# A change to a kernel

A Trainium2 kernel in Tile. Each change is traced through the code before it is run; then its result is given, and at the end why.

## The inputs

From the reference program:

~~~python
D_MODEL = 2048
BATCH = 1
SEQ = 256
DEPTH = 1
HEAD_DIM = 128
GRID_W = 64
Q_BLOCK = 128
A_Q_HEADS = 8
A_KV_HEADS = 2
A_GROUP = A_Q_HEADS // A_KV_HEADS
B_HEADS = 8
WIN_ROWS_MAX = 8
WIN_COLS = 16
A_WIDTH = A_Q_HEADS * HEAD_DIM
B_WIDTH = B_HEADS * HEAD_DIM
MIX_WIDTH = A_WIDTH + B_WIDTH
A_KV_WIDTH = A_KV_HEADS * HEAD_DIM
IN_WIDTH = A_WIDTH + 2 * A_KV_WIDTH + 3 * B_WIDTH
D_FF = 4 * D_MODEL
PLE_DIM = 256
ROPE_THETA = 10000.0
ROPE_AXIS_DIM = HEAD_DIM // 2
NORM_EPS = 1e-6
CTX_LEN = 256
D_CONV = D_MODEL // 2
CONV_WIDTH = 31
CONV_PAD = (CONV_WIDTH - 1) // 2
D_HGRN = D_MODEL // 2
HGRN_HEAD_DIM = 128
HGRN_HEADS = D_HGRN // HGRN_HEAD_DIM
HGRN_CHUNK = 64
D_FF_2 = 4 * D_MODEL
N_MOD = 6
EPS = 1e-6
D_IN = 5 * D_HGRN + 2 * D_CONV + 2 * D_MODEL
_drawn_inputs = setup_inputs
def setup_inputs(seed=0):
    out = dict(first_inputs(seed))
    for name, value in second_inputs(seed + 1).items():
        if name != "x":
            out[name + "_2"] = value
    return out
def setup_inputs(seed=0):
    import zlib
    import numpy as np
    out = dict(_drawn_inputs(seed))
    spreads = {}
    factors = {'q_norm': 3.73,
     'k_norm': 3.203,
     'pre_ple_norm': 5.635,
     'ctx_2': 8.0,
     'c_ctx_2': 8.0,
     'b_mod_2': 3.637,
     'norm_pre_mix_2': 5.952,
     'norm_post_mix_2': 7.9,
     'norm_pre_mlp_2': 6.643,
     'norm_post_mlp_2': 7.849,
     'conv_dw_b_2': 64.0,
     'conv_ln_g_2': 64.0,
     'conv_ln_b_2': 200.0,
     'hgrn_lb_logits_2': 8.0,
     'hgrn_norm_g_2': 8.0}
    for name, (base, spread) in spreads.items():
        noise = np.random.default_rng([zlib.crc32(name.encode()), seed]).standard_normal(out[name].shape)
        drawn = base * np.exp(spread * noise) if base else spread * noise
        out[name] = __import__('jax').numpy.asarray(drawn.astype(out[name].dtype))
    for name, factor in factors.items():
        out[name] = (out[name] * factor).astype(out[name].dtype)
    return out
~~~

## The kernel

This version passes the check below. Parts that the changes do not touch are left out, as marked.

~~~python
import math
from collections import deque
from contextlib import ExitStack
import numpy as np
import concourse.bacc as bacc
import concourse.bass as bass
import concourse.tile as tile
from concourse import bass_utils, mybir
from concourse._compat import with_exitstack
F32 = mybir.dt.float32
F32R = mybir.dt.float32r
U8 = mybir.dt.uint8
AF = mybir.ActivationFunctionType
ALU = mybir.AluOpType
AX = mybir.AxisListType
P = 128
T = 256
D = 2048
KT = D // P
FF = 8192
NB = 512
HD = 128
EPS = 1e-6
SCALE = 1.0 / math.sqrt(HD)
NEG = -1.0e30
GRID_W = 64
CONV_W = 31
LOOK_DMA = 6
LOOK_SPLIT = 3
CREDIT = 1.4
VEC_A = 16
VEC_M = 102
VEC_C = 14
COLS = {}
def _col_layout():
    off = 0
    for name, n in (
        ("pre_mix_norm", 16), ("pre_mlp_norm", 16), ("pre_ple_norm", 16),
        ("norm_pre_mix_2", 16), ("norm_pre_mlp_2", 16), ("norm_post_mix_2", 16), ("norm_post_mlp_2", 16), ("c_2", 16), ("c_ctx_2", 16),
        ("b_mod_2", 96), ("conv_dw_b_2", 8), ("conv_ln_g_2", 8), ("conv_ln_b_2", 8),
        ("hgrn_norm_g_2", 8), ("hgrn_lb_logits_2", 32), ("conv_dw_w_2", 8 * CONV_W),
    ):
        COLS[name] = (off, n)
        off += n
    return off
NCOLS = _col_layout()
class Lhs:
    def __init__(self):
        self.parts, self.ready = {}, set()
    def put(self, k0, hi, lo):
        for i in range(hi.shape[1]):
            self.parts[k0 + i] = (hi[:, i], lo[:, i])
    def __getitem__(self, kt):
        return self.parts[kt]
class Unit:
    def __init__(self, mode, w, lhs, evac=None, kts=None, first=True, last=True, ps=None, pre=None,
                 half=None, tail=False):
        self.mode, self.w, self.lhs, self.evac = mode, w, lhs, evac
        self.kts = list(kts) if kts is not None else list(range(w.shape[0] // P))
        self.first, self.last, self.pre, self.half, self.tail = first, last, pre, half, tail
        self.ps = ps if ps is not None else {}
@with_exitstack
def tile_two_blocks(ctx: ExitStack, tc: tile.TileContext, a: dict):
    nc = tc.nc
    PS = bass.MemoryType.PSUM
    pool = lambda n, b, **kw: ctx.enter_context(tc.tile_pool(name=n, bufs=b, **kw))
    cp = pool("cp", 1)
    big = pool("big", 6)
    mid = pool("mid", 2)
# ... lines 70 to 74 left out
    rawp = pool("rawp", 6)
    hip = pool("hip", 4)
# ... lines 77 to 79 left out
    ctx.enter_context(tc.manual_schedule())
    act, dve, pool_e, pe = nc.scalar, nc.vector, nc.gpsimd, nc.tensor
    cnt = [0]
    def nm(s):
        cnt[0] += 1
        return f"{s}_{cnt[0]}"
    def slot(dt=F32):
        return big.tile([P, 4096], dt, tag="big", name=nm("big"))
    def slot8(dt=F32):
        return mid.tile([P, 2048], dt, tag="mid", name=nm("mid"))
    def t4(dt=F32):
        return tmp.tile([P, 1024], dt, tag="tmp", name=nm("tmp"))
    def t2():
        return t2p.tile([P, 512], F32, tag="t2", name=nm("t2"))
    def st(n):
        return stp.tile([P, 16], F32, tag="st", name=nm("st"))[:, 0:n]
    def bank():
        return msp.tile([P, 512], F32, tag="ms", name=nm("ms"))
    def lhs16(lhs):
        h, l = slot(F32R), slot(F32R)
        lhs.put(0, h.rearrange("p (k t) -> p k t", t=T), l.rearrange("p (k t) -> p k t", t=T))
        return lhs
    def lhs_pair(lhs, k0, t):
        s = t.rearrange("p (a k t) -> p a k t", a=2, t=T)
        lhs.put(k0, s[:, 0], s[:, 1])
        return s[:, 0], s[:, 1]
    def stt(out, in0, scalar, in1, op0=ALU.mult, op1=ALU.add):
        dve.scalar_tensor_tensor(out, in0, scalar, in1, op0=op0, op1=op1)
    def tt(out, in0, in1, op):
        dve.tensor_tensor(out=out, in0=in0, in1=in1, op=op)
    def ts(out, in0, s1, s2=None, op0=ALU.mult, op1=None):
        if op1 is None:
            dve.tensor_scalar(out, in0, s1, None, op0=op0)
        else:
            dve.tensor_scalar(out, in0, s1, s2, op0=op0, op1=op1)
    def actf(out, in_, func, **kw):
        act.activation(out=out, in_=in_, func=func, **kw)
    def f32(ap):
        return ap.bitcast(F32)
    cols = cp.tile([P, NCOLS], F32, name="cols")
    ident = cp.tile([P, P], F32, name="ident")
    ones = cp.tile([P, P], F32, name="ones")
    hmask = cp.tile([P, 14, 64], U8, name="hmask")
    nhalf = cp.tile([P, 1], F32, name="nhalf")
    modc = cp.tile([P, 128], F32, name="modc")
    silc = cp.tile([P, 32], F32, name="silc")
    lbt = cp.tile([P, 32], F32, name="lbt")
    sblk = cp.tile([P, 64], F32, name="sblk")
    def col(name, i=None):
        o, n = COLS[name]
        return cols[:, o:o + n] if i is None else cols[:, o + i:o + i + 1]
    lanes = {"a": deque(), "b": deque(), "c": deque()}
    credit = [0.0]
    def run_lane(k):
        q = lanes[k]
        if not q:
            return False
        try:
            credit[0] -= next(q[0]) or 0.0
        except StopIteration:
            q.popleft()
            return run_lane(k)
        return True
    def tick():
        credit[0] = max(min(credit[0] + CREDIT, CREDIT), -1.5)
        run_lane("a")
        for k in ("c", "b"):
            if credit[0] > 0:
                run_lane(k)
        n = 3 if len(vops) > 6 else 2
        while vops and n and (credit[0] > 0 or len(vops) > 4):
            vops.popleft()()
            credit[0] -= 0.67
            n -= 1
    def flush(ks="acb"):
        while any(run_lane(k) for k in ks):
            pass
    def need(lhs, kt):
        while kt not in lhs.ready:
            assert any(run_lane(k) for k in "acb"), "operand never made"
    def rms_pow(out, ss, n):
        tmpv = st(out.shape[1])
        ts(tmpv, ss, 1.0 / n, EPS, ALU.mult, ALU.add)
        pool_e.tensor_tensor(out=out, in0=tmpv, in1=nhalf.to_broadcast([P, out.shape[1]]), op=ALU.pow)
    def split_into(lhs, kt, src):
        hi, lo = lhs[kt]
        actf(hi, src, AF.Copy)
        tt(lo, src, f32(hi), ALU.subtract)
    def tr_block(src, b, lhs, s1, b1=None):
        for pr in range(2):
            pb = bank().rearrange("p (j t) -> p j t", j=2)
            for j in range(2):
                kt = 4 * b + 2 * pr + j
                for h in range(2):
                    pe.transpose(pb[:, j, h * P:(h + 1) * P], src[:, h, kt * P:(kt + 1) * P], ident)
            for j in range(2):
                kt = 4 * b + 2 * pr + j
                hi, lo = lhs[kt]
                if b1 is None:
                    actf(hi, pb[:, j], AF.Copy, scale=s1[:, kt:kt + 1])
                    stt(lo, pb[:, j], s1[:, kt:kt + 1], f32(hi), ALU.mult, ALU.subtract)
                else:
                    actf(hi, pb[:, j], AF.Identity, scale=s1[:, kt:kt + 1], bias=b1[:, kt:kt + 1])
                    y = t2()[:, 0:T]
                    if j == 0:
                        ts(y, pb[:, j], s1[:, kt:kt + 1], b1[:, kt:kt + 1], ALU.mult, ALU.add)
                    else:
                        actf(y, pb[:, j], AF.Identity, scale=s1[:, kt:kt + 1], bias=b1[:, kt:kt + 1])
                    tt(lo, y, f32(hi), ALU.subtract)
                lhs.ready.add(kt)
    nsl = lambda w, c0: w[:, c0:c0 + NB]
    subs = []
    def add(u):
        for i in range(0, len(u.kts), 2):
            subs.append((u, i, min(2, len(u.kts) - i)))
    raws, his, los = {}, {}, {}
    def emit_dma(i):
        u, k0, n = subs[i]
        raw = rawp.tile([P, 2, NB], F32, tag="raw", name=nm("raw"))
        r0 = u.kts[k0] * P
        nc.sync.dma_start(out=raw[:, 0:n], in_=u.w[r0:r0 + n * P, :].rearrange("(k p) n -> p k n", p=P))
        raws[i] = raw
    def emit_split(i):
        u, k0, n = subs[i]
        raw = raws.pop(i)
        hi = hip.tile([P, 2, NB], F32R, tag="whi", name=nm("whi"))
        lo = lop.tile([P, 2, NB], F32R, tag="wlo", name=nm("wlo"))
        actf(hi[:, 0:n], raw[:, 0:n], AF.Copy)
        tt(lo[:, 0:n], raw[:, 0:n], f32(hi[:, 0:n]), ALU.subtract)
        his[i], los[i] = hi, lo
    def emit_vec(i):
        u, k0, n = subs[i]
        u.evac(u, raws.pop(i), k0, n)
    def emit_mm(i):
        u, k0, n = subs[i]
        if k0 == 0:
            if u.pre is not None:
                u.pre()
            if u.first:
                u.ps["t"] = accp.tile([P, 1024], F32, tag="acc", name=nm("acc"))
        ps = u.ps["t"]
        held.append((his.pop(i), los.pop(i), [u.kts[k0 + j] for j in range(n)]))
        done = k0 + n == len(u.kts)
        tail = u.tail and k0 + 4 >= len(u.kts)
        if u.mode == "nat":
            for s in range(2):
                if s == 0:
                    nat_mm(u, ps, held[-1:], s)
                elif not tail:
                    nat_mm(u, ps, held, s)
                elif done:
                    u.half(ps, 0)
                    nat_mm(u, ps, held, s)
        else:
            hi, lo, kts = held[0]
            for j, kt in enumerate(kts):
                need(u.lhs, kt)
                xh, xl = u.lhs[kt]
                first, last = u.first and kt == u.kts[0], u.last and kt == u.kts[-1]
                for b in range(4):
                    o = ps[:, b * T:(b + 1) * T]
                    sl = slice(b * P, (b + 1) * P)
                    pe.matmul(o, lhsT=hi[:, j, sl], rhs=xh, start=first and b % 2 == 0, stop=False)
                    pe.matmul(o, lhsT=hi[:, j, sl], rhs=xl, start=False, stop=False)
                    pe.matmul(o, lhsT=lo[:, j, sl], rhs=xh, start=False, stop=last and b % 2 == 1)
        if not tail or done:
            held.clear()
        if done:
            credit[0] -= 1.2
            if u.half is not None:
                if not tail:
                    u.half(ps, 0)
                u.half(ps, 1)
            elif u.evac is not None:
                u.evac(ps)
    held = []
    def nat_mm(u, ps, parts, s):
        o = ps[:, s * NB:(s + 1) * NB]
        sl = slice(s * P, (s + 1) * P)
        for hi, lo, kts in parts:
            for j, kt in enumerate(kts):
                need(u.lhs, kt)
                xh, xl = u.lhs[kt]
                first, last = u.first and kt == u.kts[0], u.last and kt == u.kts[-1]
                pe.matmul(o, lhsT=xh[:, sl], rhs=hi[:, j], start=first, stop=False)
                pe.matmul(o, lhsT=xh[:, sl], rhs=lo[:, j], start=False, stop=False)
                pe.matmul(o, lhsT=xl[:, sl], rhs=hi[:, j], start=False, stop=last)
    rows = lambda ap: ap.rearrange("(s p) d -> p s d", p=P)
    H = {"x": slot().rearrange("p (s d) -> p s d", s=2), "dram": a["x"][0]}
    h, xin = H["x"], rows(a["x"][0])
    def spill():
        H["dram"] = drp.tile([T, D], F32, name=nm("xs"))
        pool_e.dma_start(out=rows(H["dram"]), in_=H["x"])
    def reload():
        H["x"] = slot().rearrange("p (s d) -> p s d", s=2)
        pool_e.dma_start(out=H["x"], in_=rows(H["dram"]))
    nc.sync.dma_start(out=ident, in_=a["ident"])
    nc.scalar.dma_start(out=cols, in_=a["cols"])
    def load_x(b):
        nc.sync.dma_start(out=h[:, :, b * NB:(b + 1) * NB], in_=xin[:, :, b * NB:(b + 1) * NB])
    dve.memset(ones, 1.0)
    dve.memset(nhalf, -0.5)
    lhs_in = lhs16(Lhs())
    def rowtile(dst, src, n):
        pool_e.dma_start(out=dst, in_=src.rearrange("(o n) -> o n", o=1).to_broadcast([P, n]))
    rstd0 = cp.tile([P, 2], F32, name="rstd0")
    rstd1 = cp.tile([P, 2], F32, name="rstd1")
    att = slot()
    qaT = att[:, 0:2048].rearrange("p (h t) -> p h t", h=8)
    kaT = att[:, 2048:2560].rearrange("p (h t) -> p h t", h=2)
    va = att[:, 2560:3072].rearrange("p (s c) -> p s c", s=2)
    tabs = att[:, 3072:4096].rearrange("p (k s d) -> p k s d", k=4, s=2)
    def start_task():
        ss = st(8)
        for b in range(4):
            tr_block(h, b, lhs_in, col("pre_mix_norm"))
            yield 0.0
        for b in range(4):
            for s in range(2):
                actf(t2(), h[:, s, b * NB:(b + 1) * NB], AF.Square, accum_out=ss[:, s * 4 + b:s * 4 + b + 1])
            if b == 1:
                yield 0.0
        s2 = st(2)
        dve.tensor_reduce(out=s2, in_=ss.rearrange("p (s b) -> p s b", s=2), axis=AX.X, op=ALU.add)
        rms_pow(rstd0, s2, D)
        yield 0.0
    def prep_task():
        for _ in range(8):
            yield 0.0
        silu_c()
        yield 0.1
        lg = col("hgrn_lb_logits_2").rearrange("p (d l h) -> p d l h", d=2, l=2)
        mx, e0, e1 = st(16), st(16), st(16)
        v = lambda x: x.rearrange("p (d h) -> p d h", d=2)
        tt(v(mx), lg[:, :, 0], lg[:, :, 1], ALU.max)
        tt(v(e0), lg[:, :, 0], v(mx), ALU.subtract)
        tt(v(e1), lg[:, :, 1], v(mx), ALU.subtract)
        actf(e0, e0, AF.Exp)
        actf(e1, e1, AF.Exp)
        tt(e1, e1, e0, ALU.add)
        dve.reciprocal(out=e1, in_=e1)
        tt(lbt[:, 0:16], e0, e1, ALU.mult)
        ts(lbt[:, 16:32], lbt[:, 0:16], -1.0, 1.0, ALU.mult, ALU.add)
        yield 0.6
        hm = t4()[:, 0:896].rearrange("p (l t) -> p l t", l=14)
        pool_e.dma_start(out=hm, in_=a["hmask"])
        for _ in range(4):
            yield 0.0
        dve.tensor_copy(hmask, hm)
        yield 1.0
        cs = t2().rearrange("p (k s d) -> p k s d", k=2, s=2)
        pool_e.dma_start(out=cs, in_=a["rope"])
        gq = t2()
        pool_e.dma_start(out=gq, in_=a["qkn"].rearrange("(o k) d -> o (k d)", o=1).to_broadcast([P, 512]))
        gq = gq.rearrange("p (k o d) -> p k o d", k=4, o=1)
        for _ in range(4):
            yield 0.0
        for k in range(4):
            tt(tabs[:, k], cs[:, k % 2], gq[:, k].to_broadcast([P, 2, HD]), ALU.mult)
        S["tabs"] = True
        yield 1.5
    lanes["a"].append(start_task())
    lanes["b"].append(prep_task())
    mixT = lhs16(Lhs())
    def ev_scaled(dst, ps, rstd):
        for s in range(2):
            actf(dst[:, s], ps[:, s * NB:(s + 1) * NB], AF.Copy, scale=rstd[:, s:s + 1])
    def norm_rope_task(nat, c0, nh, tab, dstT, key):
        x = nat[:, :, c0:c0 + nh * HD].rearrange("p s (h d) -> p s h d", d=HD)
        rot = t4().rearrange("p (s c) -> p s c", s=2)[:, :, 0:nh * HD].rearrange("p s (h d) -> p s h d", d=HD)
        tt(rot, x, x, ALU.mult)
        ss, rs = st(2 * nh), st(2 * nh)
        dve.tensor_reduce(out=ss.rearrange("p (s h) -> p s h", s=2), in_=rot, axis=AX.X, op=ALU.add)
        rms_pow(rs, ss, HD)
        yield 2.4
        rsb = rs.rearrange("p (s h o) -> p s h o", s=2, o=1)
        while "tabs" not in S:
            yield 0.0
        for s in range(2):
            tt(x[:, s], x[:, s], rsb[:, s].to_broadcast([P, nh, HD]), ALU.mult)
        yield 1.2
        cg, sg = tabs[:, tab], tabs[:, tab + 1]
        for s in range(2):
            xv = x[:, s].rearrange("p h (r i d) -> p h r i d", r=2, i=2)
            rv = rot[:, s].rearrange("p h (r i d) -> p h r i d", r=2, i=2)
            sv = sg[:, s].rearrange("p (o r i d) -> p o r i d", o=1, r=2, i=2)
            for i in range(2):
                tt(rv[:, :, :, i], xv[:, :, :, 1 - i], sv[:, :, :, i].to_broadcast([P, nh, 2, 32]), ALU.mult)
        yield 1.4
        for s in range(2):
            tt(x[:, s], x[:, s], cg[:, s:s + 1].to_broadcast([P, nh, HD]), ALU.mult)
            tt(x[:, s], x[:, s], rot[:, s], ALU.add)
        yield 2.4
        yield from tr_heads(nat, c0, nh, dstT, key)
    def tr_heads(nat, c0, nh, dstT, key):
        yield 0.0
        for p0 in range(0, nh, 2):
            pb = bank().rearrange("p (j t) -> p j t", j=2)
            for j in range(2):
                for s in range(2):
                    c = c0 + (p0 + j) * HD
                    pe.transpose(pb[:, j, s * P:(s + 1) * P], nat[:, s, c:c + HD], ident)
            actf(dstT[:, p0:p0 + 2], pb, AF.Copy)
            if p0 + 2 >= nh:
                S[key] = True
            yield 0.0
    def heads_task(hs, keys):
        n = len(hs)
        pt, ptT = {}, {}
        while any(k not in S for k in keys):
            yield 0.0
        for i in range(n + 2):
            if i >= 2:
                kt, _, _, v, _ = hs[i - 2]
                po = bank()[:, 0:T]
                w = ptT.pop(i - 2)
                for ks in range(2):
                    pe.matmul(po, lhsT=v[:, ks], rhs=w[:, ks], start=ks == 0, stop=ks == 1)
                split_into(mixT, kt, po)
                mixT.ready.add(kt)
            if 1 <= i <= n:
                w = pt.pop(i - 1)
                pb = bank().rearrange("p (k t) -> p k t", k=2)
                for ks in range(2):
                    for s in range(2):
                        pe.transpose(pb[:, ks, s * P:(s + 1) * P], w[:, s, ks * P:(ks + 1) * P], ident)
                wT = t2().rearrange("p (k t) -> p k t", k=2)
                actf(wT, pb, AF.Copy)
                ptT[i - 1] = wT
            if i < n:
                kt, qT, kT, v, bias = hs[i]
                pb = bank().rearrange("p (s k) -> p s k", s=2)
                for s in range(2):
                    pe.matmul(pb[:, s], lhsT=qT[:, s * P:(s + 1) * P], rhs=kT, start=True, stop=True)
                w = t2().rearrange("p (s k) -> p s k", s=2)
                src, sc = pb, SCALE
                if bias is not None:
                    row = lambda z: z.rearrange("p s (r c) -> p (s r) c", c=GRID_W)
                    stt(row(w), row(pb), SCALE, row(bias)[:, :, ::-1], ALU.mult, ALU.add)
                    src, sc = w, 1.0
                mx, sm = st(2), st(2)
                dve.tensor_reduce(out=mx, in_=src, axis=AX.X, op=ALU.max)
                ts(mx, mx, -sc)
                for s in range(2):
                    actf(w[:, s], src[:, s], AF.Exp, scale=sc, bias=mx[:, s:s + 1], accum_out=sm[:, s:s + 1])
                dve.reciprocal(out=sm, in_=sm)
                for s in range(2):
                    ts(w[:, s], w[:, s], sm[:, s:s + 1])
                pt[i] = w
            yield 1.5 if bias is None else 2.1
        S["heads", hs[0][0]] = True
    nats = {}
    def ev_qa(u):
        def f(ps):
            nat = t4().rearrange("p (s c) -> p s c", s=2)
            ev_scaled(nat, ps, rstd0)
            lanes["c"].append(norm_rope_task(nat, 0, 4, 0, qaT[:, 4 * u:4 * u + 4], ("q", u)))
        return f
    def ev_kva(ps):
        nat = t4().rearrange("p (s c) -> p s c", s=2)
        ev_scaled(nat, ps, rstd0)
        dve.tensor_copy(va, nat[:, :, 256:512])
        lanes["c"].append(norm_rope_task(nat, 0, 2, 2, kaT, "ka"))
        lanes["b"].append(heads_task([(i, qaT[:, i], kaT[:, i // 4], va[:, :, (i // 4) * HD:(i // 4 + 1) * HD], None)
                                      for i in range(8)], [("q", 0), ("q", 1), "ka"]))
    grp = {}
    def ev_b(g, which):
        def f(ps):
            if which == 0:
                while g == 1 and ("heads", 0) not in S:
                    assert run_lane("c") or run_lane("b")
                s = slot()
                grp[g] = dict(q=s[:, 0:1024].rearrange("p (h t) -> p h t", h=4),
                              k=s[:, 1024:2048].rearrange("p (h t) -> p h t", h=4),
                              v=s[:, 2048:3072].rearrange("p (s c) -> p s c", s=2),
                              m=s[:, 3072:3584].rearrange("p (s k) -> p s k", s=2))
                b8 = slot8()
                grp[g]["b"] = b8.rearrange("p (h s k) -> p h s k", h=4, s=2)
                t = a["bias_flip"]
                bv = b8.rearrange("p (h s r c) -> p h s r c", h=4, s=2, r=4)
                for hh in range(4):
                    for s in range(2):
                        for rl in range(2):
                            src = bass.AP(t.tensor, t.offset + (4 * g + hh) * 465 + (7 - 2 * s - rl) * 31 + 15 - 63,
                                          [[1, 64], [31, 4], [1, 64]])
                            pool_e.dma_start(out=bv[rl * 64:rl * 64 + 64, hh, s], in_=src)
                pool_e.dma_start(out=grp[g]["m"], in_=a["wmask"])
            gd = grp[g]
            if which == 2:
                ev_scaled(gd["v"], ps, rstd0)
                for hh in range(4):
                    tt(gd["b"][:, hh], gd["b"][:, hh], gd["m"], ALU.add)
                lanes["b"].append(heads_task([(8 + 4 * g + i, gd["q"][:, i], gd["k"][:, i],
                                               gd["v"][:, :, i * HD:(i + 1) * HD], gd["b"][:, i]) for i in range(4)],
                                             [(g, 0), (g, 1)]))
                return
            nat = t4().rearrange("p (s c) -> p s c", s=2)
            ev_scaled(nat, ps, rstd0)
            lanes["c"].append(tr_heads(nat, 0, 4, gd["q" if which == 0 else "k"], (g, which)))
        return f
    w_o = a["w_o"][0]
    S = {}
    def new_mix():
        S["mix"] = slot().rearrange("p (s d) -> p s d", s=2)
        S["ss"] = st(8)
    def sq_gain(nb, s, src, after):
        actf(t2(), src, AF.Square, accum_out=S["ss"][:, s * 4 + nb:s * 4 + nb + 1])
        tt(S["blk"][nb][:, s], src, S["gain", nb], ALU.mult)
        if after is not None:
            after(s)
    def set_blocks(mix, last=None):
        S["blk"] = [mix[:, :, nb * NB:(nb + 1) * NB] for nb in range(4)]
        if last is not None:
            S["blk"][3] = last
    def ev_mix(nb, after=None):
        def f(ps, s):
            if nb == 0 and s == 0:
                new_mix()
                set_blocks(S["mix"])
            sq_gain(nb, s, ps[:, s * NB:(s + 1) * NB], after)
        return f
    def resid_rs(s, scale=None):
        s1, rs = st(1), st(1)
        dve.tensor_reduce(out=s1, in_=S["ss"][:, s * 4:s * 4 + 4], axis=AX.X, op=ALU.add)
        if scale is not None:
            q = st(1)
            tt(q, scale[:, s:s + 1], scale[:, s:s + 1], ALU.mult)
            tt(s1, s1, q, ALU.mult)
            tt(s1, s1, q, ALU.mult)
        rms_pow(rs, s1, D)
        if scale is not None:
            tt(rs, rs, q, ALU.mult)
        return rs
    def upd(rs, b, s, dst=None):
        x = H["x"][:, s, b * NB:(b + 1) * NB]
        stt(x if dst is None else dst, S["blk"][b][:, s], rs, x, ALU.mult, ALU.add)
    def after_resid(lhs, gcol, rstd_out, scale=None):
        def f(s):
            rs = resid_rs(s, scale)
            if s == 0:
                for b in range(4):
                    upd(rs, b, s)
            else:
                lhs16(lhs)
                upd(rs, 0, s)
                upd(rs, 1, s)
                lanes["a"].append(task(rs))
        def task(rs):
# ... lines 528 to 530 left out
            for b in range(4):
                tr_block(x, b, lhs, gcol)
                if b < 2:
                    upd(rs, b + 2, 1)
# ... lines 535 to 541 left out
        return f
    def after_mod(lhs, sc0, sh0, dst, gname, ahead=None, lane="a"):
        ss, rs2 = st(8), st(2)
        def sums(s, b):
            sl = slice(b * NB, (b + 1) * NB)
            actf(t2(), H["x"][:, s, sl], AF.Square, accum_out=ss[:, s * 4 + b:s * 4 + b + 1])
        def rstd(s):
            s1 = st(1)
            dve.tensor_reduce(out=s1, in_=ss[:, s * 4:s * 4 + 4], axis=AX.X, op=ALU.add)
            rms_pow(rs2[:, s:s + 1], s1, D)
        def scale(s, b):
            sl = slice(b * NB, (b + 1) * NB)
            ts(S["mix"][:, s, sl], H["x"][:, s, sl], rs2[:, s:s + 1])
        def f(s):
            if s == 0 and ahead is not None:
                ahead()
            rs = resid_rs(s)
            if s == 0:
                for b in range(4):
                    upd(rs, b, s)
            else:
                lhs16(lhs)
                lanes[lane].append(task(rs))
        def task(rs):
# ... lines 566 to 574 left out
            for b in range(4):
                scale(0, b)
            rstd(1)
            scale(1, 0)
            yield 2.2
            for b in range(4):
                if b < 3:
                    scale(1, b + 1)
                tr_block(S["mix"], b, lhs, dst, modc[:, sh0:sh0 + 16])
                yield 2.4
            spill()
            yield 0.0
        return f
    def load_row(src, nb):
        t = t2()
        rowtile(t, src[nb * NB:(nb + 1) * NB], NB)
        S["gain", nb] = t
    u_lhs = Lhs()
    psA, psB = {}, {}
    def mlp(w_up, w_dn, lhs, pre_last, after):
        chunks = {}
        dl = [Lhs() for _ in range(4)]
        def ev_up(c, u):
            def f(ps):
                if u == 0:
                    chunks[c] = lhs_pair(dl[c // 2], 8 * (c % 2), slot(F32R))
                hi, lo = (z[:, 4 * u:4 * u + 4] for z in chunks[c])
                r = t4()
                actf(r, ps, AF.Relu)
                actf(r, r, AF.Square)
                rv = r.rearrange("p (k t) -> p k t", t=T)
                actf(hi, rv, AF.Copy)
                tt(lo, rv, f32(hi), ALU.subtract)
                k0 = 8 * (c % 2) + 4 * u
                dl[c // 2].ready.update(range(k0, k0 + 4))
            return f
        def ev_dn(d, nb):
            def f(ps):
                if d == 0 and nb == 0:
                    new_mix()
                pv = ps.rearrange("p (s c) -> p s c", s=2)
                dst = S["mix"][:, :, nb * NB:(nb + 1) * NB]
                if d == 0:
                    actf(dst, pv, AF.Copy)
                else:
                    tt(dst, dst, pv, ALU.add)
            return f
        def ev_last(nb):
            def f(ps, s):
                if nb == 3 and s == 0:
                    set_blocks(S["mix"], t4().rearrange("p (s c) -> p s c", s=2))
                elif nb == 0 and s == 0:
                    set_blocks(S["mix"])
                dst = S["mix"][:, s, nb * NB:(nb + 1) * NB]
                tt(dst, dst, ps[:, s * NB:(s + 1) * NB], ALU.add)
                sq_gain(nb, s, dst, after if nb == 3 else None)
            return f
        def up(c):
            return [Unit("T", nsl(w_up, c * 1024 + u * NB), lhs, ev_up(c, u))
                    for u in range(2)]
        def down(d):
            wd = w_dn[d * 2048:(d + 1) * 2048, :]
            if d < 3:
                return [Unit("nat", nsl(wd, nb * NB), dl[d], ev_dn(d, nb)) for nb in range(4)]
            return [Unit("nat", nsl(wd, nb * NB), dl[d], pre=pre_last(nb), half=ev_last(nb), tail=nb == 3)
                    for nb in range(4)]
# ... lines 641 to 644 left out
    def ev_vec(blk, with_ctx, st_):
        def f(u, raw, k0, n):
            def op(j, kt, c):
                def g():
                    if kt == 0 and c == 0:
                        st_["acc"] = vap.tile([P, 1024], F32, tag="vacc", name=nm("vacc")).rearrange(
                            "p (c n) -> p c n", c=2)
                    acc = st_["acc"][:, c]
                    sc = silc[:, c * 16 + kt:c * 16 + kt + 1]
                    if kt == 0:
                        ts(acc, raw[:, j], sc)
                    else:
                        stt(acc, raw[:, j], sc, acc, ALU.mult, ALU.add)
                    if kt == 15 and c == int(with_ctx):
                        lanes["a"].append(finish_vec(blk, with_ctx, st_["acc"]))
# ... lines 660 to 667 left out
        for _ in range(3):
            yield 0.0
        pb = bank()
# ... lines 671 to 681 left out
    def gate_row_task(c0, nb):
        dg = t2()
        for j in range(4):
            ts(dg[:, j * P:(j + 1) * P], ident, modc[:, c0 + nb * 4 + j:c0 + nb * 4 + j + 1])
        S["gain", nb] = t2()
        yield 0.5
        yield 0.0
        pb = bank()
        for j in range(4):
            pe.matmul(pb[:, j * P:(j + 1) * P], lhsT=ones, rhs=dg[:, j * P:(j + 1) * P], start=True, stop=True)
        actf(S["gain", nb], pb, AF.Copy)
        yield 0.0
# ... lines 694 to 700 left out
    def add_mixed(units, n):
        steps = [(u, i, min(2, len(u.kts) - i)) for u in units for i in range(0, len(u.kts), 2)]
        done = 0
        for k, step in enumerate(steps):
            subs.append(step)
            while done < n * (k + 1) // len(steps):
                subs.append(vec_all.pop(0))
                done += 1
    def silu_c():
        cc = cols[:, COLS["c_2"][0]:COLS["c_2"][0] + 32]
        actf(silc, cc, AF.Sigmoid)
        tt(silc, silc, cc, ALU.mult)
# ... lines 713 to 731 left out
    rstd2 = cp.tile([P, 2], F32, name="rstd2")
    def before_ple(nb):
        def f():
            load_row(a["post_mlp_norm"][0], nb)
            if nb == 0:
                reload()
                lanes["b"].append(p_task())
        return f
    def before_gate(nb):
        def f():
            load_row(a["post_ple_norm"][0], nb)
            if nb == 0:
                lanes["b"].append(ctx_task())
        return f
# ... lines 746 to 752 left out
    E = {}
    def p_task():
        pn = t2().rearrange("p (s c) -> p s c", s=2)
        pool_e.dma_start(out=pn, in_=a["p"][0, 0].rearrange("(s p) c -> p s c", p=P))
        for _ in range(5):
# ... lines 758 to 760 left out
        pb = bank().rearrange("p (k t) -> p k t", k=2)
# ... lines 762 to 767 left out
    def ev_proj(nb):
        def f(ps):
            if nb == 0:
                E["e"] = slot().rearrange("p (s d) -> p s d", s=2)
            actf(E["e"][:, :, nb * NB:(nb + 1) * NB], ps.rearrange("p (s c) -> p s c", s=2), AF.Copy)
        return f
# ... lines 774 to 799 left out
    def mk_scale(dst, sc0, gname):
        stt(dst, modc[:, sc0:sc0 + 16], 1.0, col(gname), ALU.add, ALU.mult)
    def norm_mod_task(src, xn, lhs, s1, b1):
        ss, rs = st(8), st(2)
        for b in range(4):
# ... lines 805 to 817 left out
        for _ in range(3):
# ... lines 819 to 822 left out
    def ctx_task():
        cn = slot().rearrange("p (s d) -> p s d", s=2)
        pool_e.dma_start(out=cn, in_=a["ctx_2"][0].rearrange("(s p) d -> p s d", p=P))
        mk_scale(s_m, 16, "norm_pre_mix_2")
        mk_scale(s_c, 48, "norm_pre_mix_2")
        for _ in range(14):
            yield 0.0
        lhs16(c_lhs)
        yield from norm_mod_task(cn, cn, c_lhs, s_c, modc[:, 32:48])
        reload()
        S["ctx"] = True
    w2 = a["w_in_2"][0]
    S0 = {}
    C = {}
    def lb_col(d, hd):
        return lbt[:, d * 8 + hd:d * 8 + hd + 1], lbt[:, 16 + d * 8 + hd:16 + d * 8 + hd + 1]
    def forget(f, ps, d, g):
        actf(f, ps, AF.Sigmoid)
        for i in range(4):
            lb, omlb = lb_col(d, 4 * g + i)
            fi = f[:, i * T:(i + 1) * T]
            ts(fi, fi, omlb, lb, ALU.mult, ALU.add)
    def ctx_state_task(g, d, f):
        f3 = f.rearrange("p (h t) -> p h t", t=T)
        pr = t4()
# ... lines 848 to 867 left out
        pb = bank()
# ... lines 869 to 877 left out
    def ev_ctx(g, which):
        def f(ps):
            if which == 0:
                C[g] = t4().rearrange("p (s c) -> p s c", s=2)
                actf(C[g], ps.rearrange("p (s c) -> p s c", s=2), AF.Copy)
                return
            ft = t4()
            forget(ft, ps, which - 1, g)
            lanes["b"].append(ctx_state_task(g, which - 1, ft))
        return f
    ctx_units = [Unit("nat" if k == 0 else "T", nsl(w2, 1024 * k + NB * g), c_lhs, ev_ctx(g, k))
                 for g in range(2) for k in range(3)]
    def ctx_first():
        while "ctx" not in S:
            assert run_lane("b")
# ... lines 893 to 895 left out
    V = {}
    def cwt(b, j):
        o = COLS["conv_dw_w_2"][0] + b * CONV_W + j
        return cols[:, o:o + 1]
    def ev_cg(g):
        def f(ps):
            V["sig"] = t4()
            actf(V["sig"], ps, AF.Sigmoid)
        return f
# ... lines 905 to 919 left out
    def conv_h_task():
        co, pad = V["co"], V["pad"]
        for j in range(CONV_W):
            for b in range(4):
                o = co[:, b].rearrange("p (r c) -> p r c", c=64)
                src = pad[:, b, :, j:j + 64]
                if j == 0:
                    ts(o, src, cwt(b, j), col("conv_dw_b_2", b), ALU.mult, ALU.add)
                else:
                    stt(o, src, cwt(b, j), o, ALU.mult, ALU.add)
            yield 1.6
# ... lines 931 to 967 left out
        pr = bank()[:, 0:T]
# ... lines 969 to 989 left out
    R = {}
# ... lines 991 to 1011 left out
    def hgrn_task(g):
# ... lines 1013 to 1020 left out
        on = [f[:, 1, 512 * s:512 * s + 512].rearrange("p (h c) -> p h c", h=4) for s in range(2)]
# ... lines 1022 to 1045 left out
        while m < 128:
            nb_ = 64 // m
            pss = []
            for d in range(2):
                pb = bank()
                pbv = pb.rearrange("p (s h t) -> p s h t", s=2, h=4)
                K_, Q_ = (Kf, Qf) if d == 0 else (Kb, Qb)
                for s in range(2):
                    for i in range(4):
                        sl = slice(s * P, (s + 1) * P)
                        rhs = Q_[:, i, sl].rearrange("p (j o m) -> p j o m", o=2, m=m)[:, :, 1 - d]
                        pe.matmul(pbv[:, s, i].rearrange("p (j m) -> p j m", m=m), lhsT=K_[:, i, sl], rhs=rhs,
                                  start=True, stop=True)
                pss.append(pb)
            yield 0.0
# ... lines 1061 to 1082 left out
        for d in range(2):
            pb = bank().rearrange("p (h t) -> p h t", h=4)
            K_, Q_ = (Kf, Qf) if d == 0 else (Kb, Qb)
            ss_, tt_ = (slice(0, P), slice(P, T)) if d == 0 else (slice(P, T), slice(0, P))
            for i in range(4):
                pe.matmul(pb[:, i], lhsT=K_[:, i, ss_], rhs=Q_[:, i, tt_], start=True, stop=True)
            actf(xx[:, d], pb, AF.Copy)
        yield 0.0
        tt(Qf[:, :, P:T], Qf[:, :, P:T], cur[:, 0:4, 0:1].to_broadcast([P, 4, P]), ALU.mult)
# ... lines 1092 to 1094 left out
        for s in range(2):
            po = bank().rearrange("p (h c) -> p h c", h=4)
            for i in range(4):
                hh = 4 * g + i
                vs = slice(i * P, (i + 1) * P)
                sl = slice(s * P, (s + 1) * P)
                pe.matmul(po[:, i], lhsT=sc[:, s, i], rhs=v[:, s, vs], start=True, stop=False)
                pe.matmul(po[:, i], lhsT=xx[:, 1 - s, i], rhs=v[:, 1 - s, vs], start=False, stop=False)
                pe.matmul(po[:, i], lhsT=Qf[:, i, sl], rhs=s0[:, 0, hh], start=False, stop=False)
                pe.matmul(po[:, i], lhsT=Qb[:, i, sl], rhs=s0[:, 1, hh], start=False, stop=True)
            yield 0.0
            ss, rs = st(4), st(4)
            jk = t2().rearrange("p (h c) -> p h c", h=4)
            for i in range(4):
                actf(jk[:, i], po[:, i], AF.Square, accum_out=ss[:, i:i + 1])
            rms_pow(rs, ss, HD)
            for i in range(4):
                stt(on[s][:, i], po[:, i], rs[:, i:i + 1], r["g"][:, s, i], ALU.mult, ALU.mult)
            yield 1.0
        hh, hl = lhs_pair(hg_T, 4 * g, slot8(F32R))
        for s in range(2):
            pb = bank().rearrange("p (h t) -> p h t", h=4)
            for i in range(4):
                pe.transpose(pb[:, i], on[s][:, i], ident)
            for i in range(4):
                kt = 4 * g + i
                gc = col("hgrn_norm_g_2", kt)
                hi, lo = (z[:, i, s * P:(s + 1) * P] for z in (hh, hl))
                actf(hi, pb[:, i], AF.Copy, scale=gc)
                stt(lo, pb[:, i], gc, f32(hi), ALU.mult, ALU.subtract)
                if s == 1:
                    hg_T.ready.add(kt)
            yield 1.0
    col0 = dict(i=0, f=1024, b=2048, q=3072, g=4096)
    b2 = []
    def hg_units(g):
        return [Unit("nat" if k in "ig" else "T", nsl(w2, col0[k] + NB * g), x_lhs, ev_hg(g, k)) for k in "ifbgq"]
    def conv_units(g):
        return [Unit("T", nsl(w2, 6144 + NB * g), x_lhs, ev_cg(g)), Unit("T", nsl(w2, 5120 + NB * g), x_lhs, ev_cv(g))]
    b2 += conv_units(0) + conv_units(1) + hg_units(0) + hg_units(1)
    y_T = Lhs()
    M = {}
    def ev_sig(ps):
        M["sig"] = t4()
        actf(M["sig"], ps, AF.Sigmoid)
    def ev_pw(nb):
        def f(ps):
            if nb == 0:
                M["y"] = slot().rearrange("p (n c) -> p n c", n=4)
            tt(M["y"][:, nb], M["sig"], ps, ALU.mult)
        return f
    def ev_ho(nb):
        def f(ps):
            if nb == 0:
                M["T"] = [slot(F32R).rearrange("p (k t) -> p k t", t=T) for _ in range(2)]
                y_T.put(0, *M["T"])
            y = M["y"][:, nb]
            tt(M["sig"], M["sig"], ps, ALU.mult)
            tt(y, y, M["sig"], ALU.add)
            yv = y.rearrange("p (k t) -> p k t", t=T)
            hi, lo = (z[:, 4 * nb:4 * nb + 4] for z in M["T"])
            actf(hi, yv, AF.Copy)
            tt(lo, yv, f32(hi), ALU.subtract)
            y_T.ready.update(range(4 * nb, 4 * nb + 4))
        return f
    for nb in range(4):
# ... lines 1161 to 1168 left out
    def pre_out(nb):
        def f():
            lanes["a"].append(gate_row_task(96, nb))
            if nb == 0:
                reload()
        return f
    out_units = [Unit("nat", nsl(w_out, nb * NB), y_T, half=ev_mix(nb, after_wout if nb == 3 else None), tail=nb == 3,
                      pre=pre_out(nb)) for nb in range(4)]
    for u in b2[:14]:
        add(u)
    add_mixed(b2[14:], len(vec_all) - 32)
    for u in out_units:
        add(u)
    def pre_last2(nb):
        def f():
            lanes["a"].append(gate_row_task(112, nb))
            if nb == 0:
                reload()
        return f
    def after_mlp2(s):
        rs = resid_rs(s)
        ov = rows(a["out"][0])
        for b in range(4):
            sl = slice(b * NB, (b + 1) * NB)
            upd(rs, b, s, S["mix"][:, s, sl])
            if b % 2 == 1:
                sl = slice((b - 1) * NB, (b + 1) * NB)
                (nc.sync if b == 1 else nc.scalar).dma_start(out=ov[:, s, sl], in_=S["mix"][:, s, sl])
    mlp2 = mlp(a["mlp_w1_2"][0], a["mlp_w2_2"][0], m_lhs, pre_last2, after_mlp2)
    add_mixed(mlp2[:-8], 32)
    for u in mlp2[-8:]:
        add(u)
    prods = [i for i, sub in enumerate(subs) if sub[0].mode != "vec"]
    loaded = taken = 0
    def load_ahead():
        nonlocal loaded
        while loaded < min(taken + LOOK_DMA, len(subs)):
            if loaded < 8 and loaded % 2 == 0:
                load_x(loaded // 2)
            emit_dma(loaded)
            loaded += 1
    def take(end):
        nonlocal taken
        while taken <= end:
            (emit_vec if subs[taken][0].mode == "vec" else emit_split)(taken)
            taken += 1
            load_ahead()
    load_ahead()
    for k, i in enumerate(prods):
        if k == 0:
            run_lane("a")
            take(prods[0])
            run_lane("a")
        u = subs[i][0]
        if k and subs[prods[k - 1]][0].tail and not subs[prods[k - 1]][0] is u:
            need(u.lhs, u.kts[0])
        look = LOOK_SPLIT - int(u.tail and subs[i][1] + subs[i][2] == len(u.kts))
        take(prods[min(k + min(look, k + 1), len(prods) - 1)])
        emit_mm(i)
        tick()
    take(len(subs) - 1)
    flush()
def _consts():
    n_freq = 32
    t = np.arange(T)
    freqs = (np.float32(10000.0) ** (-np.arange(n_freq, dtype=np.float32) / np.float32(n_freq))).astype(np.float32)
    tab = np.zeros((P, 2, 2, HD), np.float32)
    for rc, pos in enumerate((t // GRID_W, t % GRID_W)):
        ang = (pos.astype(np.float32)[:, None] * freqs[None, :]).astype(np.float32)
        c = np.cos(ang.astype(np.float64)).astype(np.float32).reshape(2, P, n_freq).transpose(1, 0, 2)
        s = np.sin(ang.astype(np.float64)).astype(np.float32).reshape(2, P, n_freq).transpose(1, 0, 2)
        o = rc * 64
        tab[:, 0, :, o:o + 32] = c
        tab[:, 0, :, o + 32:o + 64] = c
        tab[:, 1, :, o:o + 32] = -s
        tab[:, 1, :, o + 32:o + 64] = s
    col = t % GRID_W
    c0 = np.clip(col - 8, 0, GRID_W - 16)
    inside = (col[None, :] >= c0[:, None]) & (col[None, :] < c0[:, None] + 16)
    inside = inside.reshape(T, 4, GRID_W)[:, :, ::-1].reshape(T, T)
    wmask = np.where(inside, np.float32(0.0), np.float32(NEG)).astype(np.float32)
    wmask = np.ascontiguousarray(wmask.reshape(2, P, T).transpose(1, 0, 2))
    hm = np.zeros((P, 14, 64), np.float32)
    s = np.arange(P)
    for lev in range(7):
# ... lines 1254 to 1257 left out
        hm[:, 2 * lev + 1] = (s[:, None] // m) == (2 * j + 1)[None, :]
    return dict(rope=tab, wmask=wmask, hmask=hm, ident=np.eye(P, dtype=np.float32))
_DIRECT = (
    "x", "p", "w_in", "w_o", "post_mix_norm", "w_up", "w_down", "post_mlp_norm", "w_ple_gate",
# ... lines 1262 to 1264 left out
def _layout(inputs):
    arrs = {n: np.ascontiguousarray(np.asarray(inputs[n])) for n in _DIRECT}
    parts = []
    for name in COLS:
# ... lines 1269 to 1273 left out
        parts.append(v)
    arrs["cols"] = np.ascontiguousarray(np.concatenate(parts, axis=1))
    q, k = np.asarray(inputs["q_norm"])[0], np.asarray(inputs["k_norm"])[0]
    sw = lambda v: v.reshape(2, 2, 32)[:, ::-1].reshape(HD)
# ... lines 1278 to 1281 left out
def build(nc, arrs):
    aps = {}
    for n, v in arrs.items():
        aps[n] = nc.dram_tensor(n, v.shape, mybir.dt.from_np(v.dtype), kind="ExternalInput").ap()
    aps["out"] = nc.dram_tensor("out", (1, T, D), F32, kind="ExternalOutput").ap()
    with tile.TileContext(nc) as tc:
        tile_two_blocks(tc, aps)
def kernel(**inputs):
    arrs = _layout(inputs)
    nc = bacc.Bacc("TRN2", target_bir_lowering=False, num_devices=1)
    build(nc, arrs)
    res = bass_utils.run_bass_kernel_spmd(nc, [arrs], core_ids=[0])
    return res.results[0]["out"]
~~~

## The check

Each version is built for the chip and then run in the instruction-level simulator with its race detector on. The run must end, and the outputs must be finite and agree with the reference within bounds. A version can fail by a data race, a semaphore race, a deadlock, NaN or inf, wrong values, a read of memory that it has not written, or a refusal by the build. The simulator fills memory that was never written with NaN and refuses most reads of bytes that still belong to an earlier tile. Tile gives a tile its slot at its first write; tiles of one tag take their slots in the order in which the code first writes them, while other ready work may be reordered; a deadlock over slots is found when the kernel is built. The race detector takes semaphore waits and drains, with what follows from them, as order. Queue order serves between TensorE's matmuls and transposes, except in the row-tile case below; on another engine it does not order a compute instruction's write after an earlier compute instruction's read, whatever the distance. It also counts as data races, when nothing orders them, two engines on one PSUM bank and 32-partition quadrant, reads included; two matmuls from different row tiles of one tiling mode into one bank and quadrant; and two Pool instructions in which different Q7 cores both read or both write the same 16 partitions, the cores being counted from each operand's start partition. A wait on an engine's compute instruction covers its earlier compute instructions. Most reads of SBUF or PSUM bytes last written under another tensor's name are refused, padding included.

## Change 1, to the kernel above

~~~diff
--- before.py
+++ after.py
@@ -28,6 +28,8 @@
 LOOK_DMA = 6
 LOOK_SPLIT = 3
 CREDIT = 1.4
+TAIL = 3
+WARM = 6
 VEC_A = 16
 VEC_M = 102
 VEC_C = 14
@@ -120,6 +122,7 @@
     ident = cp.tile([P, P], F32, name="ident")
     ones = cp.tile([P, P], F32, name="ones")
     hmask = cp.tile([P, 14, 64], U8, name="hmask")
+    gain0 = cp.tile([P, 16], F32, name="gain0")
     nhalf = cp.tile([P, 1], F32, name="nhalf")
     modc = cp.tile([P, 128], F32, name="modc")
     silc = cp.tile([P, 32], F32, name="silc")
@@ -166,27 +169,29 @@
         actf(hi, src, AF.Copy)
         tt(lo, src, f32(hi), ALU.subtract)
     def tr_block(src, b, lhs, s1, b1=None):
-        for pr in range(2):
-            pb = bank().rearrange("p (j t) -> p j t", j=2)
-            for j in range(2):
-                kt = 4 * b + 2 * pr + j
-                for h in range(2):
-                    pe.transpose(pb[:, j, h * P:(h + 1) * P], src[:, h, kt * P:(kt + 1) * P], ident)
-            for j in range(2):
-                kt = 4 * b + 2 * pr + j
-                hi, lo = lhs[kt]
-                if b1 is None:
-                    actf(hi, pb[:, j], AF.Copy, scale=s1[:, kt:kt + 1])
-                    stt(lo, pb[:, j], s1[:, kt:kt + 1], f32(hi), ALU.mult, ALU.subtract)
+        for pr in range(2 * b, 2 * b + 2):
+            tr_pair(src, pr, lhs, s1, b1)
+    def tr_pair(src, pr, lhs, s1, b1=None):
+        pb = bank().rearrange("p (j t) -> p j t", j=2)
+        for j in range(2):
+            kt = 2 * pr + j
+            for h in range(2):
+                pe.transpose(pb[:, j, h * P:(h + 1) * P], src[:, h, kt * P:(kt + 1) * P], ident)
+        for j in range(2):
+            kt = 2 * pr + j
+            hi, lo = lhs[kt]
+            if b1 is None:
+                actf(hi, pb[:, j], AF.Copy, scale=s1[:, kt:kt + 1])
+                stt(lo, pb[:, j], s1[:, kt:kt + 1], f32(hi), ALU.mult, ALU.subtract)
+            else:
+                actf(hi, pb[:, j], AF.Identity, scale=s1[:, kt:kt + 1], bias=b1[:, kt:kt + 1])
+                y = t2()[:, 0:T]
+                if j == 0:
+                    ts(y, pb[:, j], s1[:, kt:kt + 1], b1[:, kt:kt + 1], ALU.mult, ALU.add)
                 else:
-                    actf(hi, pb[:, j], AF.Identity, scale=s1[:, kt:kt + 1], bias=b1[:, kt:kt + 1])
-                    y = t2()[:, 0:T]
-                    if j == 0:
-                        ts(y, pb[:, j], s1[:, kt:kt + 1], b1[:, kt:kt + 1], ALU.mult, ALU.add)
-                    else:
-                        actf(y, pb[:, j], AF.Identity, scale=s1[:, kt:kt + 1], bias=b1[:, kt:kt + 1])
-                    tt(lo, y, f32(hi), ALU.subtract)
-                lhs.ready.add(kt)
+                    actf(y, pb[:, j], AF.Identity, scale=s1[:, kt:kt + 1], bias=b1[:, kt:kt + 1])
+                tt(lo, y, f32(hi), ALU.subtract)
+            lhs.ready.add(kt)
     nsl = lambda w, c0: w[:, c0:c0 + NB]
     subs = []
     def add(u):
@@ -220,7 +225,7 @@
         ps = u.ps["t"]
         held.append((his.pop(i), los.pop(i), [u.kts[k0 + j] for j in range(n)]))
         done = k0 + n == len(u.kts)
-        tail = u.tail and k0 + 4 >= len(u.kts)
+        tail = u.tail and k0 + 2 * TAIL >= len(u.kts)
         if u.mode == "nat":
             for s in range(2):
                 if s == 0:
@@ -273,11 +278,15 @@
     def reload():
         H["x"] = slot().rearrange("p (s d) -> p s d", s=2)
         pool_e.dma_start(out=H["x"], in_=rows(H["dram"]))
-    nc.sync.dma_start(out=ident, in_=a["ident"])
-    nc.scalar.dma_start(out=cols, in_=a["cols"])
     def load_x(b):
-        nc.sync.dma_start(out=h[:, :, b * NB:(b + 1) * NB], in_=xin[:, :, b * NB:(b + 1) * NB])
+        sl = slice(b * T, (b + 1) * T)
+        nc.sync.dma_start(out=h[:, :, sl], in_=xin[:, :, sl])
+    nc.scalar.dma_start(out=ident, in_=a["ident"])
+    nc.scalar.dma_start(out=gain0, in_=a["cols"][:, 0:16])
     dve.memset(ones, 1.0)
+    warm = bank()
+    for i in range(WARM):
+        pe.matmul(warm[:, 0:P], lhsT=ones, rhs=ones, start=True, stop=True)
     dve.memset(nhalf, -0.5)
     lhs_in = lhs16(Lhs())
     def rowtile(dst, src, n):
@@ -291,20 +300,21 @@
     tabs = att[:, 3072:4096].rearrange("p (k s d) -> p k s d", k=4, s=2)
     def start_task():
         ss = st(8)
-        for b in range(4):
-            tr_block(h, b, lhs_in, col("pre_mix_norm"))
+        for pr in range(8):
+            tr_pair(h, pr, lhs_in, gain0)
+            if pr == 3:
+                nc.scalar.dma_start(out=cols, in_=a["cols"])
             yield 0.0
         for b in range(4):
             for s in range(2):
                 actf(t2(), h[:, s, b * NB:(b + 1) * NB], AF.Square, accum_out=ss[:, s * 4 + b:s * 4 + b + 1])
-            if b == 1:
-                yield 0.0
+            yield 0.0
         s2 = st(2)
         dve.tensor_reduce(out=s2, in_=ss.rearrange("p (s b) -> p s b", s=2), axis=AX.X, op=ALU.add)
         rms_pow(rstd0, s2, D)
         yield 0.0
     def prep_task():
-        for _ in range(8):
+        for _ in range(14):
             yield 0.0
         silu_c()
         yield 0.1
@@ -462,8 +472,8 @@
                         for rl in range(2):
                             src = bass.AP(t.tensor, t.offset + (4 * g + hh) * 465 + (7 - 2 * s - rl) * 31 + 15 - 63,
                                           [[1, 64], [31, 4], [1, 64]])
-                            pool_e.dma_start(out=bv[rl * 64:rl * 64 + 64, hh, s], in_=src)
-                pool_e.dma_start(out=grp[g]["m"], in_=a["wmask"])
+                            nc.sync.dma_start(out=bv[rl * 64:rl * 64 + 64, hh, s], in_=src)
+                nc.sync.dma_start(out=grp[g]["m"], in_=a["wmask"])
             gd = grp[g]
             if which == 2:
                 ev_scaled(gd["v"], ps, rstd0)
@@ -1203,8 +1213,8 @@
     def load_ahead():
         nonlocal loaded
         while loaded < min(taken + LOOK_DMA, len(subs)):
-            if loaded < 8 and loaded % 2 == 0:
-                load_x(loaded // 2)
+            if loaded < 8:
+                load_x(loaded)
             emit_dma(loaded)
             loaded += 1
     def take(end):
~~~

### Trace

**Step 1. The hunks in diff order.**
- Constants `TAIL = 3`, `WARM = 6`.
- `gain0`, a [P,16] tile in `cp`, 64 bytes per partition.
- `tr_block` is now two calls of `tr_pair`; it touches banks of tag `ms` and `t2`.
- `tail` in `emit_mm`: from `k0 + 4` to `k0 + 2 * TAIL`; touches `held`, tags `whi` and `wlo`.
- `load_x` moves 256 columns; `ident` goes to the ACT queue; `gain0` is loaded; `cols` is no longer loaded at the top.
- Six warm matmuls into one `ms` bank.
- `start_task` has eight `tr_pair` steps, the `cols` DMA at `pr == 3`, and a yield after each square block; `prep_task` waits 14 steps.
- The bias and mask loads move from the Pool queue to SP.
- `load_ahead` calls `load_x(loaded)` for `loaded` 0 to 7.

**Step 2. `tr_pair`.** `tr_block(b)` runs pairs 2b and 2b+1, and kt = 2·pr + j. For b = 3 the pairs are 6 and 7 and kt is 12 to 15, the same as 4b + 2pr + j before. The ACT and DVE reads of one bank follow the pair's four transposes. The body is otherwise unchanged, so the arithmetic is the same.

**Step 3. `load_x` and `gain0`.** Pair pr transposes columns 256·pr to 256·pr+255, and `load_x(pr)` writes exactly those. Is every load emitted before its reader? The first `load_ahead()` has taken = 0, so loaded runs 0 to 5. `take(prods[0])` sets taken = 1 and emits load 6. At k = 0 the look is min(3, 1) = 1, taken becomes 2 and load 7 is emitted. Pair 7 is transposed only at tick 5. `gain0` is written from `a["cols"][:, 0:16]`, the columns of `pre_mix_norm` (offset 0, n 16), before the lanes start. Both sources exist under those names.

**Step 4. `cols`.** The DMA is emitted at the fourth lane-a step, which is tick 1 (steps 1 and 2 run before k = 0, step 3 at tick 0). The first printed reader is `silu_c`, the 15th step of lane b, never earlier than tick 14. The write comes first. Whether a vec sub reads `silc` before that step depends on the list that holds `VEC_A`, which is left out; not guessed.

**Step 5. Warm matmuls.** `ones` is written by `dve.memset(ones, 1.0)` one line before. The output is 128 fp32 columns, inside one bank, each with start and stop. They all come from one row tile, and the PSUM page of the Trainium skill says matmul writes land in issue order. Nothing reads `warm`, so the slot is free after the sixth. Legal.

**Step 6. `TAIL = 3`.** Take a 16-kt unit: eight subs, tail subs at k0 = 10, 12, 14, called k, k+1, k+2. `hip` has four slots. At k, `take` reaches k+3. At k+1 the look is still 3, so split k+4 is emitted and needs tile k's slot. Tile k's last reader is the s = 1 matmul at k+2. Does that close a cycle? ACT waits at split k+4; PE goes on with s = 0 of k+1 and k+2, whose tiles were split before, then s = 1. `u.half(ps, 0)` reads bank 0 of the accumulator, while s = 1 writes bank 1, so PE does not wait for it. Only PE work of tick k+1 or inside `half` that depends on ACT or DVE work behind split k+4 could close the cycle. The printed tasks mostly produce before a yield and use PE after it: in `gate_row_task`, `dg` is made, two yields pass, then the matmuls. That task begins at sub 0 of its unit and ends several ticks before sub 5 if lane a is otherwise empty. What `ahead` is passed lies in left-out lines. No cycle is shown by printed code.
At a unit's end the held parts are replayed with their own `kt`, so start falls on kt 0 and stop on kt 15 in each bank.

**Step 7. Bias loads on SP.** Source and destination dtypes agree (F32), and the queue supports plain strided copies. The readers are the `ALU.add` on `gd["b"]` and `stt` later; Tile inserts the waits. SP holds its weight loads behind a slot wait, which is a delay; the slot `s` and `b8` are the same as before.

**Step 8. `start_task`, counted by hand.** Who writes `rstd0` and when? The only printed writer is `rms_pow(rstd0, s2, D)` at its end. Before the change:
- before k = 0: blocks 0, 1;
- tick 0: block 2; tick 1: block 3;
- tick 2: squares of b = 0, 1, then the yield;
- tick 3: squares 2, 3, the reduce and `rms_pow`.

After the change:
- before k = 0: pairs 0, 1;
- ticks 0 to 5: pairs 2 to 7;
- tick 6: squares b = 0; tick 7: b = 1; tick 8: b = 2; tick 9: b = 3;
- tick 10: reduce and `rms_pow(rstd0, ...)`.

`tick()` calls `run_lane("a")` exactly once, whatever the credit.

**Step 9. First reader of `rstd0`.** Every printed evacuation of the input projection reads it: `ev_scaled(nat, ps, rstd0)` in `ev_qa`, `ev_kva` and `ev_b`, and `ev_scaled(gd["v"], ps, rstd0)`. A unit over 2048 rows has 16 kts, eight subs, so `done` is true at the eighth production sub, k = 7, and `u.evac(ps)` runs inside `emit_mm(7)`, before tick 7. By then lane a has done 2 + 7 = 9 steps: eight pairs and the squares of b = 0. `rms_pow` is the 13th step.
Could `need` advance the lane? At k = 7 it asks for kts 14 and 15, added at tick 5, so its loop does not run. Could a vec sub delay k? `prods` skips vec subs, so ticks count production subs only. No other printed call drives lane a there.
So `actf(dst[:, s], ps..., AF.Copy, scale=rstd[:, s:s + 1])` is traced three ticks before any instruction writes `rstd0`. Tile's dependency tracking follows code order: the read has no producer to wait for, and the later write becomes ordered after it.

**Step 10. What could save it.** The list of the first units is left out. If the first unit were cut by `kts` and interleaved in halves with another, its evacuation would fall at k = 11, after tick 10. `psA, psB` exist for shared accumulators but are defined next to `u_lhs`, after `w_o`; their use is unseen. With whole units the read comes first.

**Step 11. Weighing.** Steps 2, 3, 5 and 7 close on printed lines, and step 4 does but for `silc`. Step 6 leaves a possible slot stall without a shown cycle. Step 9 holds on every schedule if the first input unit is a plain 16-kt unit: the scale operand comes from a tile nobody has written, found as a read of unwritten memory before any value is compared. The forecast is that failure, with the unseen unit list as the main doubt.

Verdict before the run: it reads memory that it has not written, or goes out of bounds (chance of passing: 27 in 100).

### Result

The version deadlocked.

~~~text
DeadlockException: Deadlock detected!
Tile whi_551_2879 (needed by I-2881, InstActivation from kernel.py::118) is waiting for a slot of tag 'whi' of pool 'hip' (bufs=4); all of that tag's slots are held by whi_538_2807, whi_541_2827, whi_544_2845, whi_548_2865.
Tile raw_550_2869 (needed by I-2870, InstDMACopy from kernel.py::205) is waiting for a slot of tag 'raw' of pool 'rawp' (bufs=6); all of that tag's slots are held by raw_531_2768, raw_537_2791, raw_540_2811, raw_543_2831, raw_546_2849, raw_547_2863.
If the tiles on a line above must be live at the same time, raise bufs= for their tag or give some of them another tag.
  line 1302, in kernel: build(nc, arrs)
  line 1297, in build: with tile.TileContext(nc) as tc:
~~~

## Trying a fix

Tag whi has four slots: whi_538, whi_541, whi_544 and whi_548 hold them, and I-2881, the ACT copy for whi_551, needs a fifth. The numbering fits the first tail sub k (six matmuls), with 538 to 548 as subs k to k+3. At k+1 the look is still 3, so split k+4 comes while sub k awaits its s = 1 matmuls at k+2. TAIL = 3 brought this; the old look dropped only at the last sub. What stops PE is not shown, likely its order with half(ps, 0). The raw line is likely a follower. Subtracting len(held) keeps four tiles live and TAIL = 3. Step 9's early read of rstd0 likely hides behind this; a flag makes the evacuation finish start_task first.

~~~diff
--- before.py
+++ after.py
@@ -313,4 +313,5 @@
         dve.tensor_reduce(out=s2, in_=ss.rearrange("p (s b) -> p s b", s=2), axis=AX.X, op=ALU.add)
         rms_pow(rstd0, s2, D)
+        S["rstd0"] = True
         yield 0.0
     def prep_task():
@@ -353,4 +354,6 @@
     mixT = lhs16(Lhs())
     def ev_scaled(dst, ps, rstd):
+        while "rstd0" not in S:
+            assert run_lane("a")
         for s in range(2):
             actf(dst[:, s], ps[:, s * NB:(s + 1) * NB], AF.Copy, scale=rstd[:, s:s + 1])
@@ -1233,5 +1236,5 @@
         if k and subs[prods[k - 1]][0].tail and not subs[prods[k - 1]][0] is u:
             need(u.lhs, u.kts[0])
-        look = LOOK_SPLIT - int(u.tail and subs[i][1] + subs[i][2] == len(u.kts))
+        look = LOOK_SPLIT - len(held)
         take(prods[min(k + min(look, k + 1), len(prods) - 1)])
         emit_mm(i)
~~~

Before k, k+1 and k+2 of a tail, held has 0, 1 and 2 entries, so each take ends at k+3 and no fifth whi is asked for before the s = 1 matmuls are traced. No tile is added. The rstd0 guard only moves emission of start_task forward if it is late. The main doubt is silc: prep_task now reaches silu_c six steps later, and the unprinted place of the first vec sub may precede it. Chance of passing: 72 in 100.

The patched version passed the check.

The run confirms that the deadlock is gone with `TAIL = 3` kept. The patch cures it, though it was not run on a chip; it gives up one split of look-ahead at the second and third tail subs. A fifth slot in `hip` is another place, if space and the left-out `wlo` pool allow it. The `rstd0` guard rests on left-out unit lines, was not tested alone and is not proven needed.

## Why change 1 failed

The deciding rule comes from the code and the message: under `tc.manual_schedule()` a split written before the last readers of the slot it waits for must not be needed for reaching them. Before the change, held tiles plus splits ahead made 1 + 3 in a two-sub tail, then 2 + 2, exactly the four slots of `hip`. Which instruction closes the cycle is not named.

On a chip. The build stops while the instructions are being ordered, so no program exists and nothing reaches a chip.

The trace in hindsight. Step 6 had the right slots ("split k+4 is emitted and needs tile k's slot") and then closed on "No cycle is shown by printed code". It assumed that PE could run on through k+2 while the split waited, having checked only one printed task in detail, `gate_row_task`. The `look` line, which the change left untouched, would have shown the danger: its subtraction of 1 kept a two-sub tail exactly at the limit.

Step 11 forecast the read of `rstd0` that step 9 had counted as the first failure. That count holds for whole 16-kt first units, but a deadlock stops the build before any value is read, so it could not be met first. The patched version closes it with the flag in `ev_scaled`; no run shows whether it would have failed without. So step 11 ranked the two the wrong way round.

To carry over. When a change makes a loop hold more tiles of a tag before their last read, add held tiles and look-ahead at every step of the held stretch and compare with `bufs`. If the passing code sat exactly at the limit through a special-cased look-ahead, growing that special case with the hold, or giving the tag another slot, keeps the sum within `bufs`. A sum above `bufs` is only a wait as long as the last readers can be reached without the work queued behind it; it deadlocks when they cannot.
